# A change to a kernel

A Trainium2 kernel in raw Bass. Each change is traced through the code before it is run; then its result is given, and at the end why.

## The inputs

From the reference program:

~~~python
D_MODEL = 1024
BATCH = 1
SEQ = 512
DEPTH = 1
HEAD_DIM = 64
ATTN_SCALE = HEAD_DIM ** -0.5
QBLK = 128
A_HEADS = 8
A_LATENT = 128
IDX_HEADS = 8
IDX_DIM = 64
IDX_SCALE = (IDX_HEADS * IDX_DIM) ** -0.5
TOPK_MAX = 256
B_HEADS = 4
C_GROUPS = ((128, 1), (512, 4), (2048, 16))
C_HEADS_PER_GROUP = 4
C_HEADS = C_HEADS_PER_GROUP * len(C_GROUPS)
N_BUCKETS = 32
MAX_DISTANCE = 2048
N_BIAS_HEADS = A_HEADS + B_HEADS + C_HEADS
D_FF = -(-8 * D_MODEL // (3 * 256)) * 256
N_BRANCH = 3
IN_SPLITS = (A_HEADS * HEAD_DIM, A_LATENT, IDX_HEADS * IDX_DIM, IDX_DIM, IDX_HEADS,
             B_HEADS * 2 * HEAD_DIM, B_HEADS * 2 * HEAD_DIM, B_HEADS * 2 * HEAD_DIM,
             C_HEADS * HEAD_DIM, C_HEADS * HEAD_DIM, C_HEADS * HEAD_DIM,
             D_MODEL, D_MODEL, D_MODEL)
IN_WIDTH = sum(IN_SPLITS)
EPS = 1e-6
kernel_name = 'hybrid_dsa_diff_dilated_gated_block'
_drawn_inputs = setup_inputs
def setup_inputs(seed: int = 0) -> dict:
    key = jax.random.key(seed)
    ks = jax.random.split(key, 24)
    f32 = jnp.float32
    nrm = lambda k, shape, s: jax.random.normal(k, shape, f32) * s
    gain = lambda k, shape: 1.0 + 0.02 * jax.random.normal(k, shape, f32)
    L, D = DEPTH, D_MODEL
    return {
        'x': nrm(ks[0], (BATCH, SEQ, D), 1.0),
        'c': nrm(ks[1], (BATCH, D), 1.0),
        'w_ada': nrm(ks[2], (L, D, 6 * D), D ** -0.5),
        'b_ada': nrm(ks[3], (L, 6 * D), 0.02),
        'g_norm1': gain(ks[4], (L, D)),
        'w_in': nrm(ks[5], (L, D, IN_WIDTH), D ** -0.5),
        'w_uk': nrm(ks[6], (L, A_HEADS, HEAD_DIM, A_LATENT), HEAD_DIM ** -0.5),
        'w_uv': nrm(ks[7], (L, A_HEADS, A_LATENT, HEAD_DIM), A_LATENT ** -0.5),
        'g_kv': gain(ks[8], (L, A_LATENT)),
        'lam_q1': nrm(ks[9], (L, HEAD_DIM), 0.1),
        'lam_k1': nrm(ks[10], (L, HEAD_DIM), 0.1),
        'lam_q2': nrm(ks[11], (L, HEAD_DIM), 0.1),
        'lam_k2': nrm(ks[12], (L, HEAD_DIM), 0.1),
        'g_subln': gain(ks[13], (L, 2 * HEAD_DIM)),
        'w_branch_a': nrm(ks[14], (L, A_HEADS * HEAD_DIM, D), (A_HEADS * HEAD_DIM) ** -0.5),
        'w_branch_b': nrm(ks[15], (L, B_HEADS * 2 * HEAD_DIM, D), (B_HEADS * 2 * HEAD_DIM) ** -0.5),
        'w_branch_c': nrm(ks[16], (L, C_HEADS_PER_GROUP * HEAD_DIM, D), (C_HEADS_PER_GROUP * HEAD_DIM) ** -0.5),
        'w_out': nrm(ks[17], (L, D, D), D ** -0.5),
        'g_norm2': gain(ks[18], (L, D)),
        'w_gate_up': nrm(ks[19], (L, D, 2 * D_FF), D ** -0.5),
        'w_down': nrm(ks[20], (L, D_FF, D), D_FF ** -0.5),
        'rel_bias': nrm(ks[21], (N_BUCKETS, N_BIAS_HEADS), 0.5),
        'g_final': gain(ks[22], (D,)),
    }
def setup_inputs(seed=0):
    import zlib
    import numpy as np
    out = dict(_drawn_inputs(seed))
    spreads = {}
    factors = {'g_norm1': 4.097,
     'g_kv': 8.0,
     'lam_q1': 22.987,
     'lam_k1': 34.566,
     'lam_k2': 40.128,
     'g_subln': 28.778,
     'g_norm2': 4.641,
     'g_final': 8.138,
     'lam_q2': 8.0}
    for name, (base, spread) in spreads.items():
        noise = np.random.default_rng([zlib.crc32(name.encode()), seed]).standard_normal(out[name].shape)
        drawn = base * np.exp(spread * noise) if base else spread * noise
        out[name] = __import__('jax').numpy.asarray(drawn.astype(out[name].dtype))
    for name, factor in factors.items():
        out[name] = (out[name] * factor).astype(out[name].dtype)
    return out
~~~

## The kernel

This version passes the check below. Parts that the changes do not touch are left out, as marked.

~~~python
from contextlib import ExitStack
import concourse.bass as bass
from concourse import mybir
F32 = mybir.dt.float32
F32R = mybir.dt.float32r
ALU = mybir.AluOpType
ACT = mybir.ActivationFunctionType
P = 128
D = 1024
S = 512
KT = D // P
NBLK = S // P
# ... lines 13 to 16 left out
CW = 256
# ... lines 18 to 32 left out
FL_C1 = FL_C0 + 4 * W_C0
FL_C2 = FL_C1 + 4 * W_C1
FL_W = FL_C2 + 4 * W_C1
ROW_AB, ROW_C0, ROW_C1, ROW_C2, ROW_W = 0, 640, 1024, 1280, 1536
CH_A, CH_CQK, CH_CV, CH_BQK, CH_BV, CH_Z, CH_OUT, CH_GU, CH_DN, CH_END = 0, 6, 12, 14, 18, 20, 40, 43, 65, 77
TL_A, TL_CQK, TL_CV, TL_ATT = 0, 14, 26, 30
# ... lines 39 to 46 stand in the diff
def transposed_upto(v):
    return min(v - 3 if v < MIX_B else v - 2, N_MIX - 1)
def multiplied_upto(v):
    return min((v - 3 if v < MIX_B else v - 2) - 1, N_MIX - 1)
def transposes_at(v):
    return range(max(transposed_upto(v - 1) + 1, 0), transposed_upto(v) + 1)
# ... lines 53 to 98 left out
        if dense_at(v) is not None and 0 in dense_at(v)[1]:
# ... lines 100 to 125 left out
def hybrid_block(nc, a, out):
# ... lines 127 to 129 left out
    def sem(name):
        return ctx.enter_context(nc.semaphore(name))
    with ctx:
        h_hi = place("h_hi", 0, [P, KT, S], F32R)
        h_lo = place("h_lo", 16, [P, KT, S], F32R)
        w_raw = [place(f"w_raw{s}", 32 + 8 * s, [P, KT, CW]) for s in range(2)]
        w_hi = [place(f"w_hi{s}", 48 + 8 * s, [P, KT, CW], F32R) for s in range(2)]
        w_lo = [place(f"w_lo{s}", 64 + 8 * s, [P, KT, CW], F32R) for s in range(2)]
# ... lines 138 to 150 left out
        x_T = place("x_T", R + 0, [P, KT, S])
        ada1_at = [[at + len(FIRST_KTS[q]) * k for k in range(KT)] for q, at in enumerate((0, R + 16, R + 75))]
        ada1 = [[place(f"ada1_{q}_{k}", ada1_at[q][k], [P, 2, P * len(FIRST_KTS[q])]) for k in range(KT)] for q in range(3)]
        ada1_sum = [place(f"ada1_sum{q}", R + 103 + 4 * q, [P, 2, P * len(FIRST_KTS[q])]) for q in range(3)]
        h_full = [place(f"h_full{b}", R + 93 + 2 * b, [P, S]) for b in range(4)]
# ... lines 156 to 232 left out
        c_exp, c_act, mod, amp1, amp2 = col(8), col(8), col(48), col(8), col(8)
        shift1, scale1, gate1, shift2, scale2, gate2 = (mod[:, 8 * j:8 * j + 8] for j in range(6))
# ... lines 235 to 258 left out
        w_loaded = [sem("w_loaded0"), sem("w_loaded1")]
        w_hi_made = [sem("w_hi_made0"), sem("w_hi_made1")]
        w_split = [sem("w_split0"), sem("w_split1")]
# ... lines 262 to 268 left out
        amp_ready = sem("amp_ready")
        ada1_added = sem("ada1_added")
# ... lines 271 to 276 left out
        gfin_in = sem("gfin_in")
        e_in = sem("e_in")
        e_hi_made = sem("e_hi_made")
        e_split = sem("e_split")
        ada3_added = sem("ada3_added")
        gate2_ready = sem("gate2_ready")
        sig0_made = sem("sig0_made")
# ... lines 284 to 289 stand in the diff
        wc_in = sem("wc_in")
        pe0 = sem("pe0")
        brow_out = sem("brow_out")
        rows_stored = sem("rows_stored")
        rows_copied = sem("rows_copied")
        dve_seq = sem("dve_seq")
        olat_in = sem("olat_in")
# ... lines 297 to 307 left out
        xt_read = sem("xt_read")
        h_full_made = sem("h_full_made")
        h_hi_made = sem("h_hi_made")
        h_ready = sem("h_ready")
# ... lines 312 to 416 left out
        def _(sp):
            n_loaded = [0, 0]
            def load(n, parts):
                s, k = use(n)
                if k:
                    sp.wait_ge(w_split[s], k)
                for kt, c0, src in parts:
                    sp.dma_start(w_raw[s][:, 0:kt, c0:c0 + src.shape[2]], src).then_inc(w_loaded[s], 16)
# ... lines 425 to 431 left out
            for q, kts in enumerate(FIRST_KTS):
                if q == 2:
                    sp.wait_ge(mod1_made, 1)
                for k in range(KT):
                    sp.dma_start(ada1[q][k][:], w_ada[k * P:(k + 1) * P, 0:2, kts[0] * P:(kts[-1] + 1) * P]) \
                        .then_inc(ada1_in[q % 2][k], 16)
                if q == 0:
                    load(0, [(KT, 0, cols(COL_IQ, CW))])
                    load(1, [(KT, 0, cols(COL_IQ + CW, CW))])
            load(2, [(KT, 0, cols(COL_AKV, P)), (KT, P, cols(COL_IKW, 72))])
            load(3, [(KT, 0, cols(COL_AQ, CW))])
            load(4, [(KT, 0, cols(COL_AQ + CW, CW))])
            load(5, [(KT, 0, cols(COL_CV, CW))])
            f0, f1 = n_loaded
            assert (f0, f1) == (4, 3)
            with sp.Fori(0, 3) as i:
                for j, c0 in enumerate((COL_CQ, COL_CK)):
                    s, k = use(CH_CQK + j, i, 2)
                    sp.wait_ge(w_split[s], k)
                    sp.dma_start(w_raw[s][:], w_in[:, bass.ds(c0 + i * CW, CW)].rearrange("(k p) n -> p k n", p=P)) \
# ... lines 452 to 467 left out
            with sp.Fori(0, 2) as i:
                for j, c0 in enumerate((COL_BQ, COL_BK)):
                    s, k = use(CH_BQK + j, i, 2)
                    sp.wait_ge(w_split[s], k)
                    sp.dma_start(w_raw[s][:], w_in[:, bass.ds(c0 + i * CW, CW)].rearrange("(k p) n -> p k n", p=P)) \
# ... lines 473 to 476 left out
            for n in range(A_H + B_H):
                if n < 2:
                    sp.wait_ge(shifted, MIX_C1)
                elif n - 2 < A_H:
# ... lines 481 to 495 left out
                if n == 11:
                    load(24, [(4, 0, branch_cols("w_branch_b", 0))])
                    sp.dma_start(w_raw[0][:, 4:6, :], branch_cols("w_branch_c", 0)).then_inc(wc_in, 16)
# ... lines 499 to 506 left out
            for g in range(1, 4):
# ... lines 508 to 520 left out
                sp.dma_start(w_raw[(ch + 4) % 2][:, 4:6, :], branch_cols("w_branch_c", g)).then_inc(wc_in, 16)
            def load_wide(n, src):
                b, k = use(n)
                sp.wait_ge(w_split[b], k)
# ... lines 525 to 534 left out
            for i in range(11):
                for j in range(2):
                    b, k = use(CH_GU + j, i, 2)
                    sp.wait_ge(w_split[b], k)
                    sp.dma_start(w_raw[b][:], a["w_gate_up"][0][:, i * CW + j * DFF:(i + 1) * CW + j * DFF]
# ... lines 540 to 564 left out
        def _(pool):
# ... lines 566 to 580 left out
            pool.wait_ge(consts, 2)
            power(1, rs_x, ms_x, 4)
            def hidden_full(kt):
                pool.wait_ge(amp_ready, 1 if kt in FIRST_KTS[0] else 2 if kt in FIRST_KTS[1] else 3)
                pool.wait_ge(xt_read, kt + 1)
                if kt >= 4:
# ... lines 587 to 594 stand in the diff
            pool.wait_ge(brow_out, 3)
            for r0, n, c0, w, f0 in ((0, 12, ROW_AB, W_AB, FL_AB), (12, 4, ROW_C0, W_C0, FL_C0),
                                     (16, 4, ROW_C1, W_C1, FL_C1), (20, 4, ROW_C2, W_C1, FL_C2)):
                pool.dma_start(row_dram[0, f0:f0 + n * w].rearrange("(n w) -> n w", w=w), brow[r0:r0 + n, c0:c0 + w]) \
                    .then_inc(rows_stored, 16)
            power(2, rs_kv, ms_kv, 4)
            pool.wait_ge(rows_stored, 16 * 4)
            pool.wait_ge(w_hi_made[0], 3)
            pool.dma_start(rep_dram, row_dram.to_broadcast([P, FL_W])).then_inc(rows_copied, 16)
            def mask_table(v):
# ... lines 605 to 612 left out
                pool.tensor_tensor(tm[v % 2][:, 0:w], table_of(v), score[:, off:off + w], ALU.add) \
                    .then_inc(masked, 1)
            for v in range(MIX_A - 1, MIX_B + 16 + 1):
                if MIX_A <= v + 1 < MIX_B:
                    mask_table(v + 1)
                if MIX_A <= v - 1 < MIX_B:
                    pool.wait_ge(recip_made, v - MIX_A)
                    b = nl_of(v - 1)[0][:, 0:width_of(v - 1)]
                    pool.tensor_scalar(b, b, recip[:, v - 1:v], 1.0, ALU.mult, ALU.mult).then_inc(normed, 1)
                if MIX_B <= v - 1 < N_MIX:
# ... lines 623 to 625 left out
                    pool.tensor_scalar(b, b, recip[:, k:k + 1], neg_lam, ALU.mult, ALU.mult).then_inc(normed, 1)
# ... lines 627 to 631 left out
            for b in range(NBLK):
                pool.wait_ge(out_read, b + 1)
                pool.tensor_tensor(x1[:, b, 0:HW], gated[b % 2][:], x_res[:, b, 0:HW], ALU.add).then_inc(x1_half, 1)
            pool.wait_ge(half_sq, NBLK)
            pool.tensor_scalar(ms_h, ms_h, EPS, None, ALU.add).then_inc(pool_seq, 1)
            for b in range(NBLK):
                pool.wait_ge(pool_seq, 3 + b)
                pool.wait_ge(x1_sq, b + 1)
                pool.tensor_tensor(ms_n[:, b:b + 1], ms_n[:, b:b + 1], ms_h[:, b:b + 1], ALU.add).then_inc(pool_seq, 1)
                pool.wait_ge(pool_seq, 4 + b)
                pool.tensor_tensor(rs_n[:, b:b + 1], ms_n[:, b:b + 1], half[:, 0:1], ALU.pow).then_inc(rstd1, 1)
            for b in range(NBLK):
                pool.wait_ge(dn_read, b + 1)
                pool.tensor_tensor(x1[:, b, 0:HW], gated2[b % 2][:], x1[:, b, 0:HW], ALU.add).then_inc(x2_half, 1)
            pool.wait_ge(half2_sq, NBLK)
            pool.tensor_scalar(ms_h, ms_h, EPS, None, ALU.add).then_inc(pool_seq, 1)
            pool.wait_ge(gfin_in, 16)
            for b in range(NBLK):
                pool.tensor_tensor(x1[:, b, 0:HW], x1[:, b, 0:HW], gfin_row[:, 0:HW], ALU.mult).then_inc(x2_scaled, 1)
            for b in range(NBLK):
                pool.wait_ge(pool_seq, 8 + b)
                pool.wait_ge(x2_sq, b + 1)
                pool.tensor_tensor(ms_n[:, b:b + 1], ms_n[:, b:b + 1], ms_h[:, b:b + 1], ALU.add).then_inc(pool_seq, 1)
                pool.wait_ge(pool_seq, 9 + b)
                if b == NBLK - 1:
                    pool.wait_ge(x2_sq, NBLK + 1)
                    pool.tensor_tensor(ms_n[:, b:b + 1], ms_n[:, b:b + 1], ms_q, ALU.add).then_inc(pool_seq, 1)
# ... lines 659 to 661 left out
        def _(pe):
            def chunk_ready(n, i=0, per=0):
                s, k = use(n, i, per)
                pe.wait_ge(w_split[s], k + 1)
                return s
            def tile_start(t, i=0, per=0):
# ... lines 668 to 670 left out
                elif t >= 2:
                    pe.wait_ge(tile_out[b], k)
                return b
            def project(s, t, x_hi, x_lo, kts, m0, mw=P, i=0, per=0, first=True, last=True, ready=None, bank=None):
                b = tile_start(t, i, per) if first and bank is None else use(t, i, per)[0]
                dst = tile_ps[b] if bank is None else bank
                for n, (kw, kx) in enumerate(kts):
                    wh, wl = w_hi[s][:, kw, m0:m0 + mw], w_lo[s][:, kw, m0:m0 + mw]
                    start, stop = first and n == 0, last and n == len(kts) - 1
# ... lines 680 to 684 left out
                if last:
# ... lines 686 to 709 left out
            def direct(q, k, gs=(0, 1), last=False):
                n = len(FIRST_KTS[q])
                wait_ada1(pe, q, k)
                for g in gs:
                    for m in range(n):
                        pe.matmul(sum_ps[q][g][:, m, :], ada1[q][k][:, g, m * P:(m + 1) * P],
                                  c_act[:, k:k + 1].to_broadcast([P, P]), start=k == 0 and m == 0,
                                  stop=last and m == n - 1)
            def keep_busy(n):
                for _ in range(n):
                    pe.matmul(tile_ps[1][:], ones[:], x_T[:, 0, :], start=True, stop=True)
            direct(0, 0)
            direct(0, 1)
            pe.wait_ge(x_scaled, NBLK)
            pe.wait_ge(brow_out, 3)
            def turn_x(kt):
                if kt >= 4:
                    pe.wait_ge(xt_read, kt - 3)
                for r in range(NBLK):
                    mm = pe.transpose(xt_bank(kt)[:, r * P:(r + 1) * P], x_nat[:, r, kt * P:(kt + 1) * P], ident[:])
                mm.then_inc(xt_made, 1)
            def add_up(q, g, last=True):
# ... lines 732 to 738 stand in the diff
                for kt in kts:
                    pe.wait_ge(h_ready, kt + 1)
                    wh, wl = w_hi[s][:, kt, m0:m0 + P], w_lo[s][:, kt, m0:m0 + P]
                    pe.matmul(query_ps[t][:], wh, h_hi[:, kt, :], start=kt == 0, stop=False)
                    pe.matmul(query_ps[t][:], wh, h_lo[:, kt, :], start=False, stop=False)
                    mm = pe.matmul(query_ps[t][:], wl, h_hi[:, kt, :], start=False, stop=kt == KT - 1)
                if KT - 1 in kts:
                    mm.then_inc(tile_made[t % 2], 1)
            def hi_hi(kt):
                pe.wait_ge(h_hi_made, kt + 1)
                for t in range(2):
                    pe.matmul(query_ps[t][:], w_hi[0][:, kt, t * P:(t + 1) * P], h_hi[:, kt, :], start=kt == 0, stop=False)
            def hi_lo(kt):
                for t in range(2):
                    pe.matmul(query_ps[t][:], w_lo[0][:, kt, t * P:(t + 1) * P], h_hi[:, kt, :], start=False, stop=False)
            def lo_hi(kt):
                pe.wait_ge(h_ready, kt + 1)
                for t in range(2):
                    mm = pe.matmul(query_ps[t][:], w_hi[0][:, kt, t * P:(t + 1) * P], h_lo[:, kt, :],
                                   start=False, stop=kt == KT - 1)
                    if kt == KT - 1:
                        mm.then_inc(tile_made[t], 1)
# ... lines 761 to 766 stand in the diff
                pe.wait_ge(ada1_added, N_ADDED[q] + KT - N_DIRECT[q])
                add_up(q, 0).then_inc(mod1_made, 1)
            pe.wait_ge(xt_read, 1)
            keep_busy(2)
            column_sums(0)
            keep_busy(2)
            pe.wait_ge(first_hi, 1)
            for kt in FIRST_KTS[0]:
                hi_hi(kt)
            pe.wait_ge(first_lo, 1)
            for kt in FIRST_KTS[0]:
                hi_lo(kt)
# ... lines 779 to 799 stand in the diff
                hi_lo(kt)
            for kt in FIRST_KTS[2]:
                lo_hi(kt)
            for t in range(2, 4):
                query_part(t, FIRST_KTS[2])
            pe.wait_ge(first_lo, 3)
            project(0, 4, h_hi, h_lo, straight, 0, bank=key_ps[0])
# ... lines 807 to 827 left out
            for t in (7, 8, 9):
                if t == 8:
                    s = chunk_ready(4)
                for q, n in enumerate(index_steps(t)):
                    project(s, t, h_hi, h_lo, straight[2 * q:2 * q + 2], t % 2 * P, first=q == 0, last=q == 3)
                    index_scores(n)
            s = chunk_ready(5)
            for r in range(NBLK):
                b = tile_start(10 + r)
                for q, n in enumerate(index_steps(10 + r)):
                    for kt in (range(0, 3), range(3, 6), range(6, 8))[q]:
                        hh, hl = h_hi[:, kt, r * P:(r + 1) * P], h_lo[:, kt, r * P:(r + 1) * P]
                        pe.matmul(tile_ps[b][:, 0:CW], hh, w_hi[s][:, kt, :], start=kt == 0, stop=False)
                        pe.matmul(tile_ps[b][:, 0:CW], hh, w_lo[s][:, kt, :], start=False, stop=False)
                        mm = pe.matmul(tile_ps[b][:, 0:CW], hl, w_hi[s][:, kt, :], start=False, stop=kt == KT - 1)
# ... lines 843 to 870 left out
            def scores(k):
# ... lines 872 to 880 left out
                elif v < MIX_A:
# ... lines 882 to 885 left out
                elif v < MIX_B:
# ... lines 887 to 895 left out
            def transpose_probs(v):
                if v < MIX_A:
                    pe.wait_ge(exped, v + 1)
                elif v < MIX_B:
# ... lines 900 to 908 left out
            def times_values(v):
# ... lines 910 to 914 left out
                if v % 4 == 0 and g >= 2:
                    if v < MIX_A + 8:
                        pe.wait_ge(o_read[g % 2], g // 2)
                    elif v < MIX_B + 8:
# ... lines 919 to 922 left out
                for j in range(nj):
# ... lines 924 to 928 left out
                    elif v < MIX_A:
# ... lines 930 to 932 left out
                    elif v < MIX_B:
# ... lines 934 to 966 left out
            def project_z(v):
# ... lines 968 to 970 left out
                project((CH_Z + n // 2) % 2, ATT_TILE["z", n], h_hi, h_lo, [(k, k) for k in kts], n % 2 * P,
                        first=0 in kts, last=KT - 1 in kts)
            def project_b(v):
# ... lines 974 to 977 left out
                if kind == "bqk":
                    project((CH_BQK + n // 2) % 2, t, h_hi, h_lo, [(k, k) for k in kts], n % 2 * P,
                            first=0 in kts, last=KT - 1 in kts)
# ... lines 981 to 983 left out
                for kt in kts:
                    hh, hl = h_hi[:, kt, r * P:(r + 1) * P], h_lo[:, kt, r * P:(r + 1) * P]
                    pe.matmul(tile_ps[b][:, 0:CW], hh, w_hi[s][:, kt, :], start=kt == 0, stop=False)
                    pe.matmul(tile_ps[b][:, 0:CW], hh, w_lo[s][:, kt, :], start=False, stop=False)
                    mm = pe.matmul(tile_ps[b][:, 0:CW], hl, w_hi[s][:, kt, :], start=False, stop=kt == KT - 1)
# ... lines 989 to 992 left out
            for v in range(N_STEP):
# ... lines 994 to 1002 left out
                elif v < N_MIX:
# ... lines 1004 to 1064 left out
            def wide(bank, b, wh, wl, x_hi, x_lo, kts, first, last):
                blk = slice(b * P, (b + 1) * P)
                for n, (kw, kx) in enumerate(kts):
                    start, stop = first and n == 0, last and n == len(kts) - 1
# ... lines 1069 to 1096 left out
            def first_part(n, p, banks, order):
                tok, s = slice(2 * P * p, 2 * P * (p + 1)), n % 2
                for kt, m in order:
                    if n == CH_GU:
                        pe.wait_ge(h2_ready, KT * p + kt + 1)
                    wh, wl = w_hi[s][:, kt, m * P:(m + 1) * P], w_lo[s][:, kt, m * P:(m + 1) * P]
# ... lines 1103 to 1154 left out
            def last_quarter(q, bank):
                blk, w = slice((NBLK - 1) * P, NBLK * P), slice(q * QW, (q + 1) * QW)
# ... lines 1157 to 1169 left out
        def _(act):
            def make_hi(n, t_before, i=0, per=0, tper=0, used=None, kt=KT, wide=0, part=False, n_cols=CW):
# ... lines 1172 to 1175 left out
                elif t_before is not None:
                    wait_tile_made(act, t_before, i, tper)
                if wide:
                    act.activation(t_hi[s][:, 0:wide, :], t_raw[s][:, 0:wide, :], ACT.Copy).then_inc(w_hi_made[s], 1)
                    return
                hi = nc.scalar.activation(w_hi[s][:, 0:kt, 0:n_cols], w_raw[s][:, 0:kt, 0:n_cols], ACT.Copy)
                if not part:
                    hi.then_inc(w_hi_made[s], 1)
            def evacuate(t, dst, scale=1.0, i=0, per=0, width=S, parts=P):
                wait_tile_made(act, t, i, per)
                b = t % 2
                nc.scalar.activation(dst, tile_ps[b][0:parts, 0:width], ACT.Copy, scale=scale) \
                    .then_inc(tile_out[b], 1)
            act.wait_ge(cols_ready, 1)
            act.activation(c_exp, c_col, ACT.Exp, scale=-1.0).then_inc(c_exp_made, 1)
            for b in range(NBLK):
# ... lines 1192 to 1194 left out
                act.activation(junk[b % 2][:], x_nat[:, b, :], ACT.Square, scale=D ** -0.5,
# ... lines 1196 to 1200 left out
            for b in range(2):
                act.activation(x_nat[:, b, :], x_nat[:, b, :], ACT.Copy, scale=rs_x[:, b:b + 1]).then_inc(x_scaled, 1)
            def copy_x(kt):
                act.wait_ge(xt_made, kt + 1)
                act.activation(x_T[:, kt, :], xt_bank(kt)[:], ACT.Copy).then_inc(xt_read, 1)
            def hidden_hi(kt):
                act.activation(h_hi[:, kt, :], x_T[:, kt, :], ACT.Identity, bias=shift1[:, kt:kt + 1],
                               scale=amp1[:, kt:kt + 1]).then_inc(h_hi_made, 1)
            for kt in range(KT):
                copy_x(kt)
            def hi_part(n, k0, k1, done):
                act.wait_ge(w_loaded[n], 16)
                act.activation(w_hi[n][:, k0:k1, :], w_raw[n][:, k0:k1, :], ACT.Copy).then_inc(done, 1)
            def hidden_hi_part(q):
# ... lines 1215 to 1227 stand in the diff
                act.activation(iq_split[0:DH, 2 * t, :], query_ps[t][0:DH, :], ACT.Copy)
                act.activation(iq_split[DH:P, 2 * t + 1, :], query_ps[t][DH:P, :], ACT.Copy).then_inc(iq_hi_made, 1)
            act.wait_ge(w_loaded[0], 16 * 3)
            wait_tile_made(act, 1)
            act.activation(w_hi[0][:, :, 0:P], w_raw[0][:, :, 0:P], ACT.Copy).then_inc(first_hi, 1)
            act.activation(w_hi[0][:, :, P:P + 72], w_raw[0][:, :, P:P + 72], ACT.Copy).then_inc(w_hi_made[0], 1)
# ... lines 1234 to 1241 left out
            act.activation(iw_T[64:72, :], key_ps[1][64:72, :], ACT.Copy, scale=IDX_SCALE).then_inc(ik_hi_made, 1)
# ... lines 1243 to 1261 left out
            for b in range(NBLK):
                blk = slice(b * P, (b + 1) * P)
                act.activation(junk[0][:, blk], o_ps[1][:, blk], ACT.Square, scale=P ** -0.5,
# ... lines 1265 to 1272 left out
            def evacuate_residues(t, dst, scale=1.0):
                wait_tile_made(act, t)
                nc.scalar.activation(dst.rearrange("p (r t) -> p r t", r=4),
                                     tile_ps[t % 2][:].rearrange("p (t r) -> p r t", r=4), ACT.Copy, scale=scale) \
                    .then_inc(tile_out[t % 2], 1)
            for i in range(3):
                for j, scale in enumerate((-ATTN_SCALE, 1.0)):
                    make_hi(CH_CQK + 2 * i + j + 1, TL_CQK + 4 * i + 2 * j - 1)
                    for m in range(2):
                        t, dst = TL_CQK + 4 * i + 2 * j + m, cqk[:, 2 * i + 6 * j + m, :]
                        if i == 0:
                            evacuate(t, dst, scale)
                        else:
                            evacuate_residues(t, dst, scale)
# ... lines 1287 to 1301 left out
            def exponentials(k):
                act.wait_ge(shifted, k + 1)
                b = nl_of(k)[0][:, 0:width_of(mix_of(k))]
                act.activation(b, b, ACT.Exp, bias=negmax[:, k:k + 1], scale=-1.0,
# ... lines 1306 to 1316 left out
            def split_hi(name, dst, parts=P, scale=1.0):
                t = ATT_TILE[name]
                wait_tile_made(act, t)
                act.activation(dst, tile_ps[t % 2][0:parts, :], ACT.Copy, scale=scale).then_inc(att_hi, 1)
            for v in range(N_STEP):
                if v and dense_ending_at(v - 1) is not None:
# ... lines 1323 to 1326 left out
                    elif kind == "bv":
# ... lines 1328 to 1358 left out
                if v and chunk_starting_at(v - 1) in (18, 19):
                    n = chunk_starting_at(v - 1) + 1
                    act.activation(w_hi[n % 2][:, 4:KT, :], w_raw[n % 2][:, 4:KT, :], ACT.Copy) \
                        .then_inc(w_hi_made[n % 2], 1)
                for p in products_at(v):
# ... lines 1364 to 1369 left out
                    if MIX_B <= p and p % 4 == 3:
# ... lines 1371 to 1374 left out
                        for i in range(NBLK):
                            act.activation(junk_b[:, i * P:(i + 1) * P], o_ps[g % 2][:, i * P:(i + 1) * P], ACT.Square,
                                           scale=P ** -0.5, accum_out=ms_b[:, 4 * h + i:4 * h + i + 1]) \
# ... lines 1378 to 1384 left out
                if ob_at(v) is not None:
                    split_hi(("ob", ob_at(v)), ob_hi[:, ob_at(v), :], scale=g_sub_s)
# ... lines 1387 to 1416 left out
            def square_half(b, h, made, first, done, junk_of):
# ... lines 1418 to 1420 left out
                elif h:
                    act.wait_ge(first, b + 3)
                act.activation(junk_of[b % 2][:], x1[:, b, h * HW:(h + 1) * HW], ACT.Square, scale=D ** -0.5,
# ... lines 1424 to 1432 left out
            def scale_first(b):
# ... lines 1434 to 1436 left out
                act.activation(xn[b % 2][:, 0:HW], x1[:, b, 0:HW], ACT.Copy, scale=rs_n[:, b:b + 1])                     .then_inc(xn_made[0], 1)
            def normed_hi(p, kts):
                act.wait_ge(xn_turned, 2 * p + 2)
                for kt in kts:
                    act.activation(h_hi[:, kt, 2 * P * p:2 * P * (p + 1)],
                                   first_ps[kt // 2][:, kt % 2 * 2 * P:(kt % 2 + 1) * 2 * P], ACT.Identity,
                                   bias=shift2[:, kt:kt + 1], scale=amp2[:, kt:kt + 1]).then_inc(h2_hi_made, 1)
# ... lines 1444 to 1478 left out
            for c in range(1, 12):
                if c == 1:
                    used = None
                elif c == 7:
# ... lines 1483 to 1489 left out
            for b in range(NBLK):
                if b < NBLK - 1:
                    square_half(b, 1, x2_made, half2_sq, x2_sq, sq2_junk)
                else:
                    for q in range(2):
                        act.wait_ge(x2_made, NBLK + q)
                        act.wait_ge(x2_sq, NBLK - 2 + q)
                        act.activation(sq2_junk[1 - q][:, 0:QW], x1[:, b, HW + q * QW:HW + (q + 1) * QW], ACT.Square,
                                       scale=D ** -0.5, accum_out=ms_q if q else ms_n[:, b:b + 1]).then_inc(x2_sq, 1)
                act.wait_ge(rstd2, b + 1)
                act.wait_ge(x2_scaled, b + 1)
                act.activation(o_nat[:, b, 0:HW], x1[:, b, 0:HW], ACT.Copy, scale=rs_n[:, b:b + 1]) \
# ... lines 1502 to 1505 left out
        def _(dve):
            steps = [0]
            def link(ins):
                steps[0] += 1
                ins.then_inc(dve_seq, 1)
                dve.wait_ge(dve_seq, steps[0])
            def make_lo(n, i=0, per=0, kt=KT, wide=0, n_cols=CW):
                s, k = use(n, i, per)
                dve.wait_ge(w_hi_made[s], k + 1)
                if wide:
                    dve.tensor_tensor(t_lo[s][:, 0:wide, :], t_raw[s][:, 0:wide, :],
                                      t_hi[s][:, 0:wide, :].bitcast(F32), ALU.subtract).then_inc(w_split[s], 1)
                    return
                dve.tensor_tensor(w_lo[s][:, 0:kt, 0:n_cols], w_raw[s][:, 0:kt, 0:n_cols],
                                  w_hi[s][:, 0:kt, 0:n_cols].bitcast(F32), ALU.subtract) \
                    .then_inc(w_split[s], 1)
# ... lines 1522 to 1525 left out
            link(dve.tensor_scalar(c_exp, c_exp, 1.0, None, ALU.add))
            link(dve.reciprocal(c_exp, c_exp))
            link(dve.tensor_tensor(c_act, c_exp, c_col, ALU.mult))
            dve.sem_inc(cols_ready, 1)
            dve.wait_ge(x_sq, NBLK)
            dve.tensor_scalar(ms_x, ms_x, EPS, None, ALU.add).then_inc(pow_in, 1)
            dve.wait_ge(pow_out, 1)
            for b in range(2, NBLK):
                dve.tensor_scalar(x_nat[:, b, :], x_nat[:, b, :], rs_x[:, b:b + 1], None, ALU.mult) \
                    .then_inc(x_scaled, 1)
# ... lines 1536 to 1542 stand in the diff
                    else:
                        dve.wait_ge(ada1_added, N_ADDED[q] + k - N_DIRECT[q])
                        ins = dve.scalar_tensor_tensor(out=total, in0=ada1[q][k][:, gs, :], scalar=c_act[:, k:k + 1],
                                                       in1=total, op0=ALU.mult, op1=ALU.add)
                    ins.then_inc(ada1_added, 1)
            def amplitude(q):
                dve.wait_ge(mod1_made, q + 1)
                k0, n = FIRST_KTS[q][0], len(FIRST_KTS[q])
                for g in range(2):
                    c0 = 8 * g + k0
                    ins = dve.tensor_tensor(mod[:, c0:c0 + n], sum_ps[q][g][:, 0:n, 0], b_ada[:, c0:c0 + n], ALU.add)
                link(ins)
                dve.scalar_tensor_tensor(out=amp1[:, k0:k0 + n], in0=scale1[:, k0:k0 + n], scalar=1.0,
# ... lines 1556 to 1563 stand in the diff
            amplitude(0)
            def lo_part(n, k0, k1, made, count, done):
# ... lines 1566 to 1587 stand in the diff
                dve.wait_ge(iq_hi_made, t + 1)
                for h, (d0, d1) in ((2 * t, (0, DH)), (2 * t + 1, (DH, 0))):
                    ins = dve.tensor_tensor(iq_split[d1:d1 + DH, h, :], query_ps[t][d0:d0 + DH, :],
                                            iq_split[d0:d0 + DH, h, :].bitcast(F32), ALU.subtract)
                ins.then_inc(tile_out[t % 2], 1)
            dve.wait_ge(first_hi, 3)
            dve.tensor_tensor(w_lo[0][:, :, 0:P], w_raw[0][:, :, 0:P], w_hi[0][:, :, 0:P].bitcast(F32), ALU.subtract) \
                .then_inc(first_lo, 1)
            dve.wait_ge(w_hi_made[0], 2)
            dve.tensor_tensor(w_lo[0][:, :, P:P + 72], w_raw[0][:, :, P:P + 72], w_hi[0][:, :, P:P + 72].bitcast(F32),
                              ALU.subtract).then_inc(w_split[0], 1)
# ... lines 1599 to 1602 left out
            for d1 in (0, DH):
                ins = dve.tensor_tensor(ik_lo[d1:d1 + DH, :], key_ps[1][0:DH, :], ik_hi[0:DH, :].bitcast(F32),
                                        ALU.subtract)
# ... lines 1606 to 1608 left out
            for j in range(2):
                ins = dve.tensor_tensor_reduce(out=lamj[:, j, :], in0=lamv[:, 2 * j, :], in1=lamv[:, 2 * j + 1, :],
                                               scale=1.0, scalar=0.0, op0=ALU.mult, op1=ALU.add,
                                               accum_out=lam_s[:, j:j + 1])
            ins.then_inc(lam_dot, 1)
            dve.tensor_scalar(g_sub_s, g_sub, 1.0 - LAM_INIT, None, ALU.mult)
            dve.wait_ge(lam_exped, 1)
            link(dve.tensor_tensor(neg_lam, lam_e[:, 1:2], lam_e[:, 0:1], ALU.subtract))
            dve.tensor_scalar(neg_lam, neg_lam, -LAM_INIT, None, ALU.add)
            dve.wait_ge(akv_t, 1)
            link(dve.tensor_copy(i_w, o_ps[0][:, 0:32]))
            dve.wait_ge(seen_made, 1)
            blocks = {i: (P * i * (i + 1) // 2 - P, P * (i + 1)) for i in (1, 2, 3)}
            def index_add(n):
# ... lines 1623 to 1628 left out
                dve.scalar_tensor_tensor(out=acc, in0=relu_t[n % 4][:, 0:w], scalar=i_w[:, 8 * i + h:8 * i + h + 1],
                                         in1=acc if h else seen[:, S - w:S], op0=ALU.mult, op1=ALU.add) \
                    .then_inc(idx_added, 1)
            for n in range(24):
# ... lines 1633 to 1635 left out
                if n == 12:
                    dve.wait_ge(kv_sq, NBLK)
                    dve.tensor_scalar(ms_kv, ms_kv, EPS, None, ALU.add).then_inc(pow_in, 1)
                if n == 13:
                    make_lo(6)
                if n == 17:
                    dve.wait_ge(pow_out, 2)
                    for b in range(NBLK):
                        ins = dve.scalar_tensor_tensor(out=kv_nat[:, b, :], in0=o_ps[1][:, b * P:(b + 1) * P],
                                                       scalar=rs_kv[:, b:b + 1], in1=gkv[:], op0=ALU.mult,
                                                       op1=ALU.mult)
# ... lines 1647 to 1684 left out
            dve.tensor_scalar(score[:], score[:], (TAKEN + UNSEEN) / 2, BIG, ALU.is_gt, ALU.mult) \
                .then_inc(mask_ready, 1)
            def shift(k):
# ... lines 1688 to 1702 left out
                elif v >= MIX_B and v % 4 == 0:
# ... lines 1704 to 1708 left out
                dve.tensor_tensor_reduce(out=b[:, 0:w], in0=s_ps[k % 2][:, 0:w], in1=table, scale=1.0, scalar=3e38,
                                         op0=ALU.add, op1=ALU.min, accum_out=negmax[:, k:k + 1]) \
                    .then_inc(shifted, 1)
            def split_lo(n, name, dst, hi, parts=P, scale=None):
# ... lines 1713 to 1715 left out
                if scale is None:
                    dve.tensor_tensor(dst, src, hi.bitcast(F32), ALU.subtract).then_inc(tile_out[t % 2], 1)
                else:
                    dve.scalar_tensor_tensor(out=dst, in0=src, scalar=scale, in1=hi.bitcast(F32), op0=ALU.mult,
                                             op1=ALU.subtract).then_inc(tile_out[t % 2], 1)
            n_split = 0
            for v in range(N_STEP):
# ... lines 1723 to 1735 left out
                if MIX_B <= v - 1 < N_MIX:
# ... lines 1737 to 1740 left out
                    dve.scalar_tensor_tensor(out=b0, in0=b0, scalar=recip[:, k0:k0 + 1], in1=b1, op0=ALU.mult,
                                             op1=ALU.add).then_inc(mixed, 1)
# ... lines 1743 to 1766 left out
                if v == 41:
                    dve.wait_ge(far_in, 16)
                    link(dve.tensor_tensor(by_head(c_den), by_head(negmax[:, 0:16]), far_m, ALU.min))
                    dve.tensor_tensor(c_dif[:, 0:16], c_den, negmax[:, 0:16], ALU.subtract)
                    dve.tensor_tensor(by_head(c_dif[:, 16:32]), by_head(c_den), far_m, ALU.subtract) \
                        .then_inc(c_dif_made, 1)
                if v == 43:
                    dve.wait_ge(c_exped, 1)
                    dve.tensor_tensor(c_wgt[:, 0:16], c_exp2[:, 0:16], expsum[:, 0:16], ALU.mult)
                    link(dve.tensor_tensor(by_head(c_wgt[:, 16:32]), by_head(c_exp2[:, 16:32]), far_s, ALU.mult))
                    link(dve.tensor_tensor(c_den, c_wgt[:, 0:16], c_wgt[:, 16:32], ALU.add))
                if v == 44:
                    link(dve.reciprocal(c_den, c_den))
                    for g in range(2):
                        ins = dve.tensor_tensor(c_wgt[:, 16 * g:16 * g + 16], c_exp2[:, 16 * g:16 * g + 16], c_den,
                                                ALU.mult)
                    link(ins)
                if 45 <= v < 45 + NBLK:
                    b = v - 45
                    for g, o in enumerate((o_near[:, b, :], o_far[:, b, 0:CW])):
                        o_h = o.rearrange("p (h e) -> p h e", e=DH)
                        w_h = c_wgt[:, 16 * g + 4 * b:16 * g + 4 * b + 4].unsqueeze(2).to_broadcast([P, 4, DH])
                        ins = dve.tensor_tensor(o_h, o_h, w_h, ALU.mult)
                    link(ins)
                    dve.tensor_tensor(o_near[:, b, :], o_near[:, b, :], o_far[:, b, 0:CW], ALU.add) \
                        .then_inc(oc_mixed, 1)
                h = (v - 71) // 4
                if v >= 71 and (v - 71) % 4 == 0 and h < B_H:
                    dve.wait_ge(ob_sq, 4 * h + 4)
                    cols4 = ms_b[:, 4 * h:4 * h + 4]
                    dve.tensor_scalar(cols4, cols4, EPS, None, ALU.add).then_inc(pow_in, 1)
                h = (v - 72) // 4
                if v >= 72 and (v - 72) % 4 == 0 and h < B_H:
# ... lines 1800 to 1805 left out
                    for i in range(NBLK):
                        ins = dve.tensor_scalar(olat[:, i * P:(i + 1) * P], o_ps[g % 2][:, i * P:(i + 1) * P],
                                                rs_b[:, 4 * h + i:4 * h + i + 1], None, ALU.mult)
# ... lines 1809 to 1813 left out
                if ob_at(v) is not None:
                    h = ob_at(v)
                    split_lo(n_split, ("ob", h), ob_lo[:, h, :], ob_hi[:, h, :], scale=g_sub_s)
                    n_split += 1
            assert n_split == 2 + A_H + B_H
            def product(t, dst, gate):
                wait_tile_made(dve, t)
                dve.tensor_tensor(dst, product_bank(t)[:], gate, ALU.mult).then_inc(tile_out[t % 2], 1)
            def add_ada2(n, j):
                b = j % 2
                dve.wait_ge(ada2_in[b], 32 * n + 16 * (j // 2 + 1))
                for k in range(2 * j, 2 * j + 2):
                    if k:
                        dve.wait_ge(ada2_added, 8 * n + k)
                        dve.scalar_tensor_tensor(out=ada2_sum[:], in0=ada2[b][:, k % 2, :], scalar=c_act[:, k:k + 1],
                                                 in1=ada2_sum[:], op0=ALU.mult, op1=ALU.add).then_inc(ada2_added, 1)
                    else:
                        if n:
                            dve.wait_ge(mod_made, n)
                        dve.tensor_scalar(ada2_sum[:], ada2[b][:, 0, :], c_act[:, 0:1], None, ALU.mult) \
                            .then_inc(ada2_added, 1)
            def merge_lo(g):
                for m in range(2):
                    n = 2 * g + m
                    dve.wait_ge(mg_hi_made, n + 1)
                    dve.tensor_tensor(mg_lo[:, n, :], mg[:, m, :], mg_hi[:, n, :].bitcast(F32), ALU.subtract) \
                        .then_inc(mg_split, 1)
            def merge_two(g):
                for m in range(2):
                    dve.wait_ge(tile_out[m], use(tile_z(g) + (8 if g else 2) + m)[1] + 1)
                    dve.tensor_tensor(mg[:, m, :], mg[:, m, :], gate_t[:, m, :], ALU.add).then_inc(gate_seq, 1)
            def merge_three(g, t0, gate):
# ... lines 1846 to 1848 left out
                for m in range(2):
                    wait_tile_out(dve, t0 + m)
                    dve.tensor_tensor(mg[:, m, :], mg[:, m, :], gate_t[:, m, :], ALU.add).then_inc(merged, 1)
# ... lines 1852 to 1863 left out
            for g in range(1, 4):
                ch, tl = chunk_z(g), tile_z(g)
                make_lo(ch + 1, kt=4)
                if g == 2:
                    dve.wait_ge(gate1_in, 16)
                    dve.wait_ge(mod_made, 1)
                    for j in range(2):
                        ins = dve.tensor_tensor(gate1_row[:, j * HW:(j + 1) * HW], s_ps[j][:],
                                                gate1_row[:, j * HW:(j + 1) * HW], ALU.add)
# ... lines 1873 to 1893 left out
            link(dve.tensor_tensor(mod[:, 24:40], mod_ps[:, 24:40], b_ada[:, 24:40], ALU.add))
            dve.scalar_tensor_tensor(out=amp2, in0=scale2, scalar=1.0, in1=g_n2, op0=ALU.add, op1=ALU.mult) \
# ... lines 1896 to 1898 left out
            dve.tensor_tensor(e_lo[:], e_raw[:], e_hi[:].bitcast(F32), ALU.subtract).then_inc(e_split, 1)
            make_lo(CH_OUT + 2, wide=4)
            def gate_half(b, h, bank, row, dst, made, n, read):
                dve.wait_ge(made, n)
                return dve.tensor_tensor(dst[b % 2][:], bank[:], row[:, h * HW:(h + 1) * HW], ALU.mult) \
                    .then_inc(read, 1)
            def second_half(b, bank, row, dst, src, made, read, done):
                gate_half(b, 1, bank, row, dst, made, NBLK + b + 1, read)
                dve.wait_ge(read, NBLK + b + 1)
                dve.tensor_tensor(x1[:, b, HW:D], dst[b % 2][:], src[:, b, HW:D], ALU.add).then_inc(done, 1)
# ... lines 1909 to 1915 left out
            def normed_part(p, kt):
# ... lines 1917 to 1920 left out
                dve.tensor_scalar(n_u[n % 2][:], first_ps[kt // 2][:, kt % 2 * 2 * P:(kt % 2 + 1) * 2 * P],
                                  amp2[:, kt:kt + 1], shift2[:, kt:kt + 1], ALU.mult, ALU.add).then_inc(n_u_made, 1)
            def normed_lo(p, kt):
                n, tok = KT * p + kt, slice(2 * P * p, 2 * P * (p + 1))
# ... lines 1925 to 1933 left out
            def scale_second(b):
# ... lines 1935 to 1937 left out
                dve.tensor_scalar(xn[b % 2][:, HW:D], x1[:, b, HW:D], rs_n[:, b:b + 1], None, ALU.mult)                     .then_inc(xn_made[1], 1)
# ... lines 1939 to 1950 left out
            def add_ada3(k):
                dve.wait_ge(ada3_in, 16 * (k + 1))
                if k:
                    dve.wait_ge(ada3_added, k)
                    dve.scalar_tensor_tensor(out=ada3_sum[:], in0=ada3[:], scalar=c_act[:, k:k + 1],
                                             in1=ada3_sum[:], op0=ALU.mult, op1=ALU.add).then_inc(ada3_added, 1)
                else:
                    dve.tensor_scalar(ada3_sum[:], ada3[:], c_act[:, 0:1], None, ALU.mult).then_inc(ada3_added, 1)
            for i in range(11):
# ... lines 1960 to 1967 left out
                for m in range(2):
                    dve.wait_ge(f_hi_made, 2 * i + m + 1)
                    dve.tensor_tensor(f_lo[:, 2 * i + m, :], f_t[:, m, :], f_hi[:, 2 * i + m, :].bitcast(F32),
                                      ALU.subtract).then_inc(f_split, 1)
# ... lines 1972 to 1975 left out
            for j in range(2):
                ins = dve.tensor_tensor(gate2_row[:, j * HW:(j + 1) * HW], o_ps[j][:], ada3[:, j * HW:(j + 1) * HW],
# ... lines 1978 to 1988 left out
            def finish(b):
                dve.wait_ge(rstd2, b + 1)
                dve.scalar_tensor_tensor(out=o_nat[:, b, HW:D], in0=x1[:, b, HW:D], scalar=rs_n[:, b:b + 1],
                                         in1=gfin_row[:, HW:D], op0=ALU.mult, op1=ALU.mult).then_inc(o_done[1], 1)
# ... lines 1993 to 2041 left out
~~~

## The check

Each version is built for the chip and then run in the instruction-level simulator with its race detector on. The run must end, and the outputs must be finite and agree with the reference within bounds. A version can fail by a data race, a semaphore race, a deadlock, NaN or inf, wrong values, a read of memory that it has not written, or a refusal by the build. The simulator fills memory that was never written with NaN and refuses most reads of bytes that still belong to an earlier tile. The race detector takes semaphore waits and drains, with what follows from them, as order. Queue order serves between TensorE's matmuls and transposes, except in the row-tile case below; on another engine it does not order a compute instruction's write after an earlier compute instruction's read, whatever the distance. It also counts as data races, when nothing orders them, two engines on one PSUM bank and 32-partition quadrant, reads included; two matmuls from different row tiles of one tiling mode into one bank and quadrant; and two Pool instructions in which different Q7 cores both read or both write the same 16 partitions, the cores being counted from each operand's start partition. A wait on an engine's compute instruction covers its earlier compute instructions. Most reads of SBUF or PSUM bytes last written under another tensor's name are refused, padding included.

## Change 1, to the kernel above

~~~diff
--- before.py
+++ after.py
@@ -39,8 +39,8 @@
 MIX_C1, MIX_A, MIX_B, N_MIX = 16, 32, 64, 80
 N_STEP = 88
 FIRST_KTS = (range(0, 4), range(4, 6), range(6, 8))
-N_DIRECT = (2, 1, 1)
-N_ADDED = (0, 6, 13)
+N_DIRECT = (2, 0, 0)
+N_ADDED = (0, 6, 14)
 OC_STEPS = (49, 57)
 Z_STEPS = (66, 69, 72, 76, 80, 84)
 NL_RING, NLB_RING = 4, 7
@@ -284,6 +284,7 @@
         mod_made = sem("mod_made")
         mod1_made = sem("mod1_made")
         first_hi, first_lo = sem("first_hi"), sem("first_lo")
+        h_full_act = sem("h_full_act")
         consts = sem("consts")
         seen_made = sem("seen_made")
         topk_step = sem("topk_step")
@@ -587,8 +588,14 @@
                     pool.wait_ge(h_ready, kt - 3)
                 pool.tensor_scalar(h_full[kt % 4][:], x_T[:, kt, :], amp1[:, kt:kt + 1], shift1[:, kt:kt + 1],
                                    ALU.mult, ALU.add).then_inc(h_full_made, 1)
-            for kt in range(1, KT):
-                hidden_full(kt)
+            hidden_full(1)
+            hidden_full(2)
+            for n in range(2):
+                pool.wait_ge(w_hi_made[n], 1)
+                pool.tensor_tensor(w_lo[n][:, 4:KT, :], w_raw[n][:, 4:KT, :], w_hi[n][:, 4:KT, :].bitcast(F32),
+                                   ALU.subtract).then_inc(w_split[n], 1)
+            hidden_full(4)
+            hidden_full(7)
             for j, n in enumerate(("lam_q1", "lam_k1", "lam_q2", "lam_k2")):
                 pool.dma_start(lamv[:, j, :], a[n].to_broadcast([P, DH])).then_inc(small_in, 16)
             pool.dma_start(gkv[:], a["g_kv"].to_broadcast([P, P])).then_inc(small_in, 16)
@@ -732,7 +739,7 @@
                 n = len(FIRST_KTS[q])
                 for m in range(n):
                     mm = pe.matmul(sum_ps[q][g][:, m, :], ada1_sum[q][:, g, m * P:(m + 1) * P], ones[:],
-                                   start=False, stop=last and m == n - 1)
+                                   start=N_DIRECT[q] == 0 and m == 0, stop=last and m == n - 1)
                 return mm
             def query_part(t, kts):
                 s, m0 = t // 2, t % 2 * P
@@ -761,6 +768,11 @@
             for kt in range(KT):
                 turn_x(kt)
             def column_sums(q):
+                if N_DIRECT[q] == 0:
+                    pe.wait_ge(ada1_added, N_ADDED[q] + KT)
+                    add_up(q, 1)
+                    add_up(q, 0).then_inc(mod1_made, 1)
+                    return
                 pe.wait_ge(ada1_added, N_ADDED[q] + KT - 1 - N_DIRECT[q])
                 add_up(q, 1, last=False)
                 direct(q, KT - 1, gs=(1,), last=True)
@@ -779,21 +791,20 @@
             for kt in FIRST_KTS[0]:
                 lo_hi(kt)
             pe.wait_ge(xt_read, KT)
-            direct(1, 0)
             pe.wait_ge(first_lo, 2)
             query_part(2, FIRST_KTS[0])
+            query_part(3, range(0, 2))
             column_sums(1)
-            direct(2, 0)
-            query_part(3, FIRST_KTS[0])
+            query_part(3, range(2, 4))
             chunk_ready(0)
             for kt in FIRST_KTS[1]:
                 hi_hi(kt)
                 hi_lo(kt)
             for kt in FIRST_KTS[1]:
                 lo_hi(kt)
-            column_sums(2)
             chunk_ready(1)
             query_part(2, FIRST_KTS[1])
+            column_sums(2)
             query_part(3, FIRST_KTS[1])
             for kt in FIRST_KTS[2]:
                 hi_hi(kt)
@@ -1215,13 +1226,20 @@
                 act.wait_ge(amp_ready, q + 1)
                 for kt in FIRST_KTS[q]:
                     hidden_hi(kt)
+            def hidden_full_here(kt):
+                if kt >= 4:
+                    act.wait_ge(h_ready, kt - 3)
+                act.activation(h_full[kt % 4][:], x_T[:, kt, :], ACT.Identity, bias=shift1[:, kt:kt + 1],
+                               scale=amp1[:, kt:kt + 1]).then_inc(h_full_act, 1)
             hi_part(0, 0, 4, first_hi)
             act.wait_ge(xt_read, KT)
             hidden_hi_part(0)
+            hidden_full_here(3)
             hi_part(1, 0, 4, first_hi)
             for n in range(2):
                 hi_part(n, 4, KT, w_hi_made[n])
             hidden_hi_part(1)
+            hidden_full_here(5)
             hidden_hi_part(2)
             def query_hi(t):
                 wait_tile_made(act, t)
@@ -1536,7 +1554,7 @@
             def add_part(q, ks):
                 for k in ks:
                     wait_ada1(dve, q, k)
-                    gs = slice(0, 1 if k == KT - 1 else 2)
+                    gs = slice(0, 1 if (q, k) == (0, KT - 1) else 2)
                     total = ada1_sum[q][:, gs, :]
                     if k == N_DIRECT[q]:
                         ins = dve.tensor_scalar(total, ada1[q][k][:], c_act[:, k:k + 1], None, ALU.mult)
@@ -1556,8 +1574,10 @@
                                          in1=g_n1[:, k0:k0 + n], op0=ALU.add, op1=ALU.mult).then_inc(amp_ready, 1)
             def hidden_lo(kt):
                 dve.wait_ge(h_hi_made, kt + 1)
-                if kt:
-                    dve.wait_ge(h_full_made, kt)
+                if kt in (1, 2, 4, 7):
+                    dve.wait_ge(h_full_made, {1: 1, 2: 2, 4: 3, 7: 4}[kt])
+                elif kt in (3, 5):
+                    dve.wait_ge(h_full_act, {3: 1, 5: 2}[kt])
                 dve.tensor_tensor(h_lo[:, kt, :], h_full[kt % 4][:], h_hi[:, kt, :].bitcast(F32), ALU.subtract) \
                     .then_inc(h_ready, 1)
             add_part(0, range(2, KT))
@@ -1566,22 +1586,30 @@
                 dve.wait_ge(made, count)
                 dve.tensor_tensor(w_lo[n][:, k0:k1, :], w_raw[n][:, k0:k1, :], w_hi[n][:, k0:k1, :].bitcast(F32),
                                   ALU.subtract).then_inc(done, 1)
+            def full_here(kt):
+                link(dve.tensor_scalar(h_full[kt % 4][:], x_T[:, kt, :], amp1[:, kt:kt + 1], shift1[:, kt:kt + 1],
+                                       ALU.mult, ALU.add))
             dve.wait_ge(xt_read, 1)
             dve.wait_ge(amp_ready, 1)
-            link(dve.tensor_scalar(h_full[0][:], x_T[:, 0, :], amp1[:, 0:1], shift1[:, 0:1], ALU.mult, ALU.add))
+            full_here(0)
             lo_part(0, 0, 4, first_hi, 1, first_lo)
-            for kt in FIRST_KTS[0]:
-                hidden_lo(kt)
+            hidden_lo(0)
+            hidden_lo(1)
+            add_part(1, range(0, 1))
+            hidden_lo(2)
+            hidden_lo(3)
             lo_part(1, 0, 4, first_hi, 2, first_lo)
             add_part(1, range(1, KT))
-            lo_part(0, 4, KT, w_hi_made[0], 1, w_split[0])
-            add_part(2, range(1, 3))
+            add_part(2, range(0, 2))
             amplitude(1)
+            add_part(2, range(2, 3))
             for kt in FIRST_KTS[1]:
                 hidden_lo(kt)
             add_part(2, range(3, KT))
-            lo_part(1, 4, KT, w_hi_made[1], 1, w_split[1])
             amplitude(2)
+            dve.wait_ge(xt_read, 7)
+            dve.wait_ge(amp_ready, 3)
+            full_here(6)
             for kt in FIRST_KTS[2]:
                 hidden_lo(kt)
             def query_lo(t):
~~~

### Trace

1. Hunks in order.
 a. `N_DIRECT` goes from (2,1,1) to (2,0,0), `N_ADDED` from (0,6,13) to (0,6,14). This touches `ada1_added` and `sum_ps[1..2]`.
 b. New semaphore `h_full_act`.
 c. Pool: `hidden_full` only for kt 1, 2, 4, 7. Two new subtracts on `w_raw/w_hi/w_lo[n][:, 4:KT, :]` increment `w_split[n]`.
 d. `add_up` sets start when `N_DIRECT[q] == 0`.
 e. `column_sums` gets a branch without `direct`.
 f. PE: `direct(1,0)` and `direct(2,0)` go, `query_part(3)` is split, `column_sums(2)` moves later.
 g. ACT: `hidden_full_here` for kt 3 and 5.
 h. `add_part` keeps both halves for q 1 and 2.
 i. `hidden_lo` waits on `h_full_made` or `h_full_act`.
 j. DVE: `full_here(0)` and `full_here(6)`, a new order, and the `lo_part(n, 4, KT, ...)` calls removed.

2. Counts of `ada1_added`. q 0 adds k 2..7, giving 6. q 1 adds k 0..7, giving 14. q 2 adds eight, giving 22. The DVE waits `N_ADDED[q] + k - N_DIRECT[q]`: q 1, k 1 waits 7; k 4 waits 10; k 7 waits 13. q 2, k 1 waits 15 and k 7 waits 21. k 0 takes the `tensor_scalar` arm, with `gs` 0:2 matching the full source. PE waits 14 and 22. For q 0 it still waits 5, then 6, and `(q, k) == (0, KT - 1)` keeps the one-half case. All agree.

3. Do the start flags lose a sum? For q 1, `start` is true at m 0 only. By the Trainium skill's PSUM page that clears the bits of the whole bank in the written quadrants, so m 1 overwrites where the bits are clear. Each g is finished before the next begins. For q 0 start stays False behind `direct(0, 0)`. For q 1 and 2 the values come out right even if both g shared a bank, each in its own columns.

4. Do the moved PE groups meet another reader's bank? The bank addresses are left out. `column_sums(1)` still follows `xt_read` KT. `query_part(3, range(0, 2))` opens its group before `column_sums(1)`; `column_sums(2)` runs before the `key_ps[0]` projection. No printed line shows a collision.

5. `h_full` slots. kt 4 in slot 0 is written by Pool after `h_ready` 1, so after `hidden_lo(0)` has read. kt 5 in slot 1 is written by ACT after `h_ready` 2. kt 7 in slot 3 is written by Pool after `h_ready` 4. kt 6 in slot 2 is written by the DVE after its own read in `hidden_lo(2)`. Queue order does not order that pair, but `dve.wait_ge(amp_ready, 3)` waits on an instruction of `amplitude(2)`, which is later than that read and so covers it. The link then orders the write of kt 6 before `hidden_lo(6)`.

6. `h_full` counts. Pool increments `h_full_made` 1, 2, 3, 4 for kt 1, 2, 4, 7, as in the dictionary. ACT increments `h_full_act` 1 and 2 for kt 3 and 5. ACT reads its own `x_T` behind `act.wait_ge(xt_read, KT)`, and `amp1`/`shift1` behind `amp_ready` 1 and 2. Identity with bias and scale computes the same affine as `hidden_hi`, so the low part is still the residue.

7. Is there a cycle? PE needs `ada1_added` 14, which the DVE reaches after `first_hi` 2 and after `h_ready` 4; ACT supplies the former before any wait on `amp_ready` 2. The DVE then waits `mod1_made` 2 from PE. PE's `chunk_ready(0)` needs the Pool subtract, which needs `w_hi_made[0]` 1 from ACT before its second amplitude wait. `hidden_lo(5)` needs ACT kt 5, which needs only `h_ready` 2. PE's `column_sums(2)` needs 22, which comes after `hidden_lo(5)`. Pool kt 7 needs `amp_ready` 3, ahead of `hidden_lo(7)`. The chain runs forward.

8. The Pool subtract: operands are all in SBUF, `w_hi` bitcast to F32 as the DVE did. Its halves kt 4..7 of `w_lo` do not meet the DVE's kt 0..3. `pool.wait_ge(w_hi_made[n], 1)` orders it after ACT's write. PE reads behind `chunk_ready`, and `w_split` still gets one increment per chunk.

9. What else hung on that increment? SP runs `load(2, ...)`, with `s, k = use(n)` giving slot 0, k 1, then `sp.wait_ge(w_split[s], k)`, so `w_split[0]` at 1, then DMAs write `w_raw[0][:, 0:8, ...]`. Readers of chunk 0 in `w_raw[0]` are ACT kt 0..3, ACT kt 4..7, the DVE in `lo_part(0, 0, 4, first_hi, 1, first_lo)`, and now Pool kt 4..7. Formerly `w_split[0]` was incremented by a DVE instruction later than `lo_part(0, 0, 4)`, so the wait covered that read. Now Pool increments it.

10. Does Pool's increment follow the DVE's read another way? Pool's waits before it are `amp_ready` 1, `xt_read` 2 and 3, then `w_hi_made[0]` 1. `amp_ready` 1 is from `amplitude(0)`, issued before `lo_part(0, 0, 4)`. `w_hi_made[0]` comes from ACT, whose waits up to there are `xt_read` 8, `amp_ready` 1 and `w_loaded`. `hidden_full_here(3)` skips the `h_ready` wait, since kt is below 4. None takes `first_lo` or any `h_ready`.

11. Does SP hold another order? In front of `load(2)` the printed wait is `mod1_made` 1, which PE raises before `amplitude(0)` and so before the DVE's read. `first_lo` is waited on only by PE in the printed lines, and nothing of PE after that reaches SP here. So the DVE read of `w_raw[0][:, 0:4, :]` and the DMA write to it are unordered.

12. Slot 1 is the same: `load(3)` waits `w_split[1]` 1, raised by Pool after `w_hi_made[1]` 1. The DVE's `lo_part(1, 0, 4, first_hi, 2, first_lo)` reads `w_raw[1][:, 0:4, :]` after `hidden_lo(3)`, which no wait of Pool or SP covers. SP lines 425 to 431 are left out, but the loads and their wait are printed.

13. Weighing: counts, accumulation and the `h_full` ring hold. The removed DVE increments carried the release of the first half of `w_raw`, and the Pool increments do not. The detector goes by waits, so it should report DMA writes of chunk 2 against the DVE's read even if timing happens to be kind. Should timing be unkind, wrong values would follow, but the race is met first. The forecast is a data race on `w_raw[0]`, with `w_raw[1]` next.

Verdict before the run: it fails with a data race (chance of passing: 5 in 100).

### Result

The version failed with a data race.

~~~text
RaceCondition: Single-core race (core 0)
WRITE(w_raw0_51) without proper synchronization with prior op READ(w_raw0_51) which is DVE instruction #19, but this WRITE is only synchronized with DVE instructions through #17. The current op is SDMA packets on HWDGE queue of SP (qSPDynamicHW) engines 0,1,2,3,4,5,6,7,8,9,10,11,12,13,14,15 (#36 on engine 0).
Prior Instruction I-6387 : DVE TensorTensor wait:S[first_hi]>=1 out=[dt.float32r@w_lo0_55_set:[[2048, 128], [1, 1024]]] in=[dt.float32@w_raw0_51_set:[[2048, 128], [1, 1024]], dt.float32@w_hi0_53_set:[[2048, 128], [1, 1024]]] op=AluOpType.subtract  update:S[first_lo]++1
Current Instruction I-233 :  SP DMACopy wait:S[w_split0]>=1 out=[dt.float32@w_raw0_51_set:[[2048, 128], [256, 8], [1, 128]]] in=[dt.float32@in_w_in_dram_set+512:[[8136, 128], [1041408, 8], [1, 128]]] queue=qSPDynamicHW mode=Copy oob_is_err=True cce_op=AluOpType.bypass single_packet=False ant_dge_precooked=True  update:S[w_loaded0]+=16
~~~

## Trying a fix

Steps 9 to 12 found it: SP's DMACopy on `w_split0` >= 1 overwrites `w_raw0_51` and is unordered with the read of it by DVE instruction #19, covered only through #17. SP must wait on that read's `first_lo`, 1 for slot 0 and 2 for slot 1, leaving Pool's chain free.

~~~diff
--- before.py
+++ after.py
@@ -440,5 +440,7 @@
                     load(0, [(KT, 0, cols(COL_IQ, CW))])
                     load(1, [(KT, 0, cols(COL_IQ + CW, CW))])
+            sp.wait_ge(first_lo, 1)
             load(2, [(KT, 0, cols(COL_AKV, P)), (KT, P, cols(COL_IKW, 72))])
+            sp.wait_ge(first_lo, 2)
             load(3, [(KT, 0, cols(COL_AQ, CW))])
             load(4, [(KT, 0, cols(COL_AQ + CW, CW))])
~~~

The waits put both DVE reads before the DMA writes, and through `w_loaded` before ACT rewrites `w_hi`. Later increments of `first_lo` come from the same engine, in order. Neither count needs chunk 2 or 3: the last `ada1` loads are issued earlier, and only count 3 needs chunk 2, so no cycle appears. The main risk is a second fault, in a left-out overlay of `ada1` or in a bank shared by the moved PE groups. Chance of passing: 84 in 100.

The patched version passed the check.

The pass confirms that waits on `first_lo` in SP close the race, and that they bring no deadlock or semaphore race; it was not run on a chip. The patch cures the fault by a real order and gives up nothing of the change, only the freedom of loads 2 and 3 to start before the DVE's reads end. "SP must wait" is too strong: Pool could wait on `first_lo` before each subtract. The run tested neither of the two SP waits alone, and that Pool form was not run.

## Why change 1 failed

A wait on an engine's compute instruction covers its earlier compute instructions, a rule from the check's text, and nothing that another engine has yet to do. Before the change the DVE's own `lo_part(0, 4, KT, w_hi_made[0], 1, w_split[0])`, issued after its first-half read, protected these lines.

A chip is exposed too (not run): the Trainium skill's architecture overview says engines run in parallel and synchronize only through semaphores. A late DVE would read chunk 2's weights, giving a wrong `w_lo[0]`.

The trace in hindsight. Steps 9 to 11 decided it, and their conclusion holds. Step 10's lists leave out earlier waits, such as Pool's on `consts` and ACT's on `cols_ready` and `xt_made`; those are met before the DVE's read and do not cover it. Step 7 is wrong that ACT's kt 5 needs only `h_ready` 2: `hidden_full_here(5)` stands behind `hidden_hi_part(1)`, which waits on `amp_ready` 2. That comes from `amplitude(1)`, ahead of `hidden_lo(5)` on the DVE, so no cycle follows. Recounted: 6, 14 and 22 for `ada1_added`, waits 7, 13, 15 and 21, and the `h_full` counts all hold. Step 12's second race, on `w_raw[1]`, is in no message, but the code supports it; in the patched version `sp.wait_ge(first_lo, 2)` closes it. Step 4 rested on left-out bank addresses; the pass of the patched version, which keeps the PE order, settles that for the check, as it does the cycle question of step 7.

To carry over. When part of a buffer's reading moves to another engine along with the semaphore increment that releases the buffer, list every reader left on the old engine and check that the refilling DMA still waits on something that follows each of them.
